# A change to a kernel

A Trainium2 kernel in raw Bass. Each change is traced through the code before it is run; then its result is given, and at the end why.

## The inputs

From the reference program:

~~~python
D_MODEL = 1024
BATCH = 1
SEQ = 1024
DEPTH = 2
GRID_W = 64
CTX_LEN = 256
HEAD_DIM = 64
ROPE_THETA = 10000.0
EPS = 1e-6
ATTN_SCALE = HEAD_DIM ** -0.5
Q_BLOCK = 128
ATT_WIDTH = D_MODEL // 2
ATT_HEADS = ATT_WIDTH // HEAD_DIM
ATT_KV_HEADS = ATT_HEADS // 4
ATT_GROUP = ATT_HEADS // ATT_KV_HEADS
ATT_KV_WIDTH = ATT_KV_HEADS * HEAD_DIM
POOL_WINDOWS = (2, 4, 8, 16)
POOL_WIDTH = D_MODEL // 4
POOL_GROUP_DIM = POOL_WIDTH // len(POOL_WINDOWS)
NA_WIDTH = D_MODEL // 4
NA_HEADS = NA_WIDTH // HEAD_DIM
NA_KH_MAX = 8
NA_KW = 16
MIX_WIDTH = ATT_WIDTH + POOL_WIDTH + NA_WIDTH
IN_SPLITS = (ATT_WIDTH, ATT_KV_WIDTH, ATT_KV_WIDTH, ATT_WIDTH,
             POOL_WIDTH, POOL_WIDTH,
             NA_WIDTH, NA_WIDTH, NA_WIDTH, NA_WIDTH)
IN_OFFSETS = tuple(int(o) for o in np.cumsum((0,) + IN_SPLITS))
IN_WIDTH = IN_OFFSETS[-1]
SPLIT_POINTS = IN_OFFSETS[1:-1]
DEPTH_2 = 1
CHUNK = 64
PLE_DIM = 256
FOX_HEADS = 8
FOX_HEAD_DIM = 64
RWKV_HEADS = 8
DECAY_LORA = 64
def setup_inputs(seed=0):
    out = dict(first_inputs(seed))
    for name, value in second_inputs(seed + 1).items():
        if name != "x":
            out[name + "_2"] = value
    return out
def setup_inputs(seed=0):
    import zlib
    import numpy as np
    out = dict(_drawn_inputs(seed))
    spreads = {}
    factors = {'att_q_gain': 8.0,
     'att_k_gain': 8.0,
     'pool_scale': 3.705,
     'na_q_gain': 8.0,
     'na_k_gain': 8.0,
     'na_rpb': 8.0,
     'k_k_2': 3.84,
     'gn_g_2': 4.255,
     'gn_b_2': 22.029,
     'g_ple_2': 200.0,
     'g_ffn_2': 3.304,
     'conv_b_2': 3.218,
     'p_2': 8.0,
     'w_ple_gate_2': 8.0,
     'w_ple_up_2': 8.0}
    for name, (base, spread) in spreads.items():
        noise = np.random.default_rng([zlib.crc32(name.encode()), seed]).standard_normal(out[name].shape)
        drawn = base * np.exp(spread * noise) if base else spread * noise
        out[name] = __import__('jax').numpy.asarray(drawn.astype(out[name].dtype))
    for name, factor in factors.items():
        out[name] = (out[name] * factor).astype(out[name].dtype)
    return out
~~~

## The kernel

This version passes the check below. Parts that the changes do not touch are left out, as marked.

~~~python
from contextlib import ExitStack
import concourse.bass as bass
import numpy as np
from concourse import mybir
ACT = mybir.ActivationFunctionType
ALU = mybir.AluOpType
AX_X = mybir.AxisListType.X
F32 = mybir.dt.float32
F32R = mybir.dt.float32r
P = 128
D = 1024
KD = D // P
SEQ = 1024
CTX = 256
TOK = SEQ + CTX
HD = 64
GRID_W = 64
ROWS = SEQ // GRID_W
DEPTH = 2
BANK = 512
# ... lines 21 to 28 left out
CHUNK = 64
D_FF = 2816
FF_TILES = D_FF // P
FOX_TILES = 4
C_LOW = 32
R_TILES = 4
R_ALL = 3 * R_TILES + 2
R_HEADS = 2 * R_TILES
N_CHUNKS = SEQ // CHUNK
# ... lines 38 to 77 left out
    for part in (0, C_LOW):
# ... lines 79 to 94 left out
class Counter:
    def __init__(self, eng, sem):
        self.eng, self.sem, self.n = eng, sem, 0
# ... lines 98 to 101 left out
class Program:
    def __init__(self, nc, ins, out, stack):
        self.nc, self.ins, self.out, self.stack = nc, ins, out, stack
        self.acc = stack.enter_context(nc.psum_tensor("acc", [P, 2, 3 * BANK], F32))
        self.aux = stack.enter_context(nc.psum_tensor("aux", [P, 2, BANK], F32))
        self.names = 0
        self.semaphores = []
    def sbuf(self, st, name, shape, dtype=F32, side="left"):
        self.names += 1
        return st.enter_context(self.nc.sbuf_tensor(f"{name}_{self.names}", shape, dtype, side=side))
    def alike(self, st, name, shape):
        with ExitStack() as before:
            plain = self.sbuf(before, name + "_plain", shape)
        return plain, self.sbuf(st, name, shape, F32R)
    def pair(self, st, name, shape, side="left"):
        return (self.sbuf(st, name + "_hi", shape, F32R, side), self.sbuf(st, name + "_lo", shape, F32R, side))
    def sem(self, name):
        self.names += 1
        self.semaphores.append(self.nc.alloc_semaphore(f"{name}_{self.names}"))
        return self.semaphores[-1]
# ... lines 122 to 126 left out
    for _ in range(times):
        pg.nc.tensor.matmul(bank[:, 0:P], pg.dense[:], pg.dense[:], start=True, stop=True)
def weight_tiles(w, col0=0):
    return lambda t: w[bass.ds(t + col0 // P, 1)].rearrange("t p k n -> p (t k) n")
def load(pg, pairs):
    loaded = pg.sem("operands_loaded")
# ... lines 133 to 138 left out
def full(ap):
    return ap.bitcast(F32)
class Weights:
    def __init__(self, pg, st, nk, ahead=None):
        self.ahead = ahead is not None
        if ahead:
            self.raw, self.hi, self.lo = ahead.raw, ahead.hi, ahead.lo
        else:
            self.raw = pg.sbuf(st, "weights", [P, 2, nk, P])
            self.hi, self.lo = pg.pair(st, "weights", [P, 2, nk, P])
        self.ones = pg.ones[:].to_broadcast([P, nk * P]).rearrange("p (k n) -> p k n", n=P)
        self.loaded = [pg.sem("weights_loaded") for _ in range(2)]
        self.rounded, self.parted = pg.sem("weights_rounded"), pg.sem("weights_parted")
        self.first_rounded = pg.sem("first_weights_rounded")
# ... lines 153 to 161 stand in the diff
        self.hi, self.lo = pg.pair(st, "weights", [P, 2, nk, P], side)
    def begin(self):
        self.loaded = [self.pg.sem("ahead_loaded") for _ in range(2)]
        self.rounded, self.parted = self.pg.sem("ahead_rounded"), self.pg.sem("ahead_parted")
        self.extra_loaded = self.pg.sem("ahead_extra")
    def fetch(self, queue):
        for b in range(2):
            queue.dma_start(self.raw[:, b], self.tiles(b)).then_inc(self.loaded[b], 16)
        for dst, src in self.extra:
            queue.dma_start(dst, src).then_inc(self.extra_loaded, 16)
        if self.extra:
            queue.wait_ge(self.extra_loaded, 16 * len(self.extra))
    def high(self, act, b):
        act.wait_ge(self.loaded[b], 16)
        self.pg.nc.scalar.copy(self.hi[:, b], self.raw[:, b]).then_inc(self.rounded, 1)
# ... lines 177 to 182 stand in the diff
        sp.sem_inc(w.loaded[1], 16)
    else:
# ... lines 185 to 195 left out
def part_first(nc, dve, w):
    if w.ahead:
        dve.sem_inc(w.half_parted, 1)
        dve.sem_inc(w.parted, 4)
        return
    dve.sem_inc(w.parted, 2)
    pieces = [(0, slice(0, w.half), w.half_loaded, w.half_parted), (0, slice(w.half, None), w.loaded[0], w.parted),
              (1, slice(0, None), w.loaded[1], w.parted)]
    for j, (b, ks, loaded, parted) in enumerate(pieces):
# ... lines 205 to 234 left out
def multiply(pg, pe, w, rhs, acc, chunks, nk, acc_ready, acc_free, n, turns=1, maker=None, beside=None):
    nc = pg.nc
    def product(b, c0, cn, kr):
        out, cols, k = acc[:, b, c0:c0 + cn], slice(c0, c0 + cn), kr
        hi, lo = rhs[b] if turns == 2 else rhs
# ... lines 240 to 264 left out
        for c0, cn in chunks:
# ... lines 266 to 297 left out
def gemm_store(pg, w_of, n, rhs, z, chunks, nk=KD, func=None, loads=()):
# ... lines 299 to 302 left out
        acc_ready, acc_free, loaded = pg.sem("acc_ready"), pg.sem("acc_free"), pg.sem("operands_loaded")
# ... lines 304 to 328 left out
def gemm_residual(pg, cn, w_of, n, rhs, x, parts, nk, store=None, squares=None, maker_in=None, beside_in=None, x_source=None, ahead=None, following=None, late=False):
# ... lines 330 to 332 left out
    with ExitStack() as st:
        w = Weights(pg, st, nk, ahead)
        maker = maker_in(st) if maker_in else None
# ... lines 336 to 338 left out
        n_here = n - 1 if late else n
# ... lines 340 to 345 left out
        with nc.Block() as block:
# ... lines 347 to 382 left out
            def _(pool):
# ... lines 384 to 386 left out
                part_weights(nc, pool, w, acc_ready, n)
# ... lines 388 to 394 stand in the diff
                if maker:
# ... lines 396 to 432 left out
            def _(act):
                for t in range(len(x_loaded)):
                    act.dma_start(x[:, t, :], x_source[:, t, :]).then_inc(x_loaded[t], 16)
# ... lines 436 to 438 left out
                for t in range(n_here if store is not None or squares else 0):
                    act.wait_ge(acc_free, t + 3)
                    if store is not None:
                        act.dma_start(store[:, t, :], x[:, t, 0:SEQ]).then_inc(stored, 16)
                    if squares:
# ... lines 444 to 446 left out
                    if beside and t >= 2:
# ... lines 448 to 453 stand in the diff
                if store is not None:
                    act.wait_ge(stored, 16 * n_here)
                if following:
                    act.wait_ge(following.rounded, 2)
class Norm:
    def __init__(self, pg, cn, x, h, gain, u, rstd_all):
        self.pg, self.cn, self.x, self.h, self.gain, self.u, self.rstd_all = pg, cn, x, h, gain, u, rstd_all
        self.spread = pg.sem("x_spread")
        self.kept, self.scaled, self.rounded = pg.sem("x_rstd"), pg.sem("x_scaled"), pg.sem("x_rounded")
        self.even_parted, self.odd_parted = pg.sem("even_parted"), pg.sem("odd_parted")
# ... lines 464 to 467 left out
    def ready(self, pe, k):
        if k % 2:
            pe.wait_ge(self.odd_parted, k // 2 + 1)
# ... lines 471 to 473 left out
        nc, pg = self.pg.nc, self.pg
# ... lines 475 to 480 left out
        nc, pg = self.pg.nc, self.pg
        hi, lo = self.h
# ... lines 483 to 489 left out
        hi, lo = self.h
# ... lines 491 to 495 left out
        hi, lo = self.h
# ... lines 497 to 507 left out
def part_tiles(pg, tiles, dst, loads=()):
    nc = pg.nc
    hi, lo = dst
    rounded, parted = pg.sem("rounded"), pg.sem("parted")
    loaded = pg.sem("operands_loaded")
# ... lines 513 to 530 left out
def head_norm(pg, cn, jobs, width, rope):
    nc, I = pg.nc, pg.ins
# ... lines 533 to 535 left out
    with ExitStack() as st:
# ... lines 537 to 542 left out
        loaded, sq_ready, sq_used = pg.sem("operands_loaded"), pg.sem("squares_ready"), pg.sem("squares_used")
        rms_ready, inverted, spread_ready, normed = pg.sem("rms_ready"), pg.sem("inverted"), pg.sem("spread_ready"), pg.sem("normed")
        rot_ready, rot_used, level_ready, done = pg.sem("rot_ready"), pg.sem("rot_used"), pg.sem("level_ready"), pg.sem("done")
        with nc.Block() as block:
# ... lines 547 to 589 left out
            def _(dve):
                dve.wait_ge(rms_ready, 1)
                nc.vector.reciprocal(rstd[:], rstd[:]).then_inc(inverted, 1)
                def scale(j):
                    z, gain = jobs[j]
# ... lines 595 to 597 left out
                def turn(j):
                    z, gain = jobs[j]
# ... lines 600 to 623 left out
class Pair:
    def __init__(self, q, maxima, blocks, v, k=None, keys=None, bias=None):
        self.q, self.k, self.keys, self.maxima, self.blocks, self.v, self.bias = q, k, keys, maxima, blocks, v, bias
def pair_attention(pg, cn, pairs, q_cols, totals, ring, first_idle, beside=None, mask=None, parts=None):
# ... lines 628 to 632 left out
    for p, pair in enumerate(pairs):
        first_exp.append(len(exps))
        for q0, qn, tiles in pair.blocks:
# ... lines 636 to 649 left out
    for b, (first, last, p, q0, qn) in enumerate(blocks):
        begin = 2 * (last + lag) + 3
# ... lines 652 to 686 left out
    for e, (p, blk, i, t, q0, qn, skip, masked) in enumerate(exps):
        whole = exps[blocks[blk][0] + 1][6] == 0
# ... lines 689 to 699 left out
    with ExitStack() as st:
# ... lines 701 to 714 left out
        out_copied, summed, inverted = pg.sem("out_copied"), pg.sem("summed"), pg.sem("inverted")
        spread, divided = pg.sem("spread"), pg.sem("divided")
        first_copied, part_rounded, parted = pg.sem("first_copied"), pg.sem("part_rounded"), pg.sem("parted")
# ... lines 718 to 734 left out
        with nc.Block() as block:
            @block.tensor
            def _(pe):
# ... lines 738 to 803 left out
                def sums(blk):
# ... lines 805 to 827 left out
            def _(act):
                def prep(p, i):
                    pair, b, cols = pairs[p], p % 2, slice(0, pairs[p].q.shape[-1])
# ... lines 831 to 875 left out
            def _(dve):
                def first_copies():
                    pair, cols, rows = pairs[0], slice(0, pairs[0].q.shape[-1]), halves[1]
# ... lines 879 to 883 left out
                def part_pair(p, hh):
                    pair, b, cols, rows, other = pairs[p], p % 2, slice(0, pairs[p].q.shape[-1]), halves[hh], halves[1 - hh]
# ... lines 886 to 910 left out
                def add(e):
                    dve.wait_ge(exp_done, per_exp * (e + 1))
                    if dve_before[e]:
                        former = max(d for d in dve_adds if d < e)
                        dve.wait_ge(pool_added, pool_before[former + 1])
                    nc.vector.tensor_tensor(beside, probs[:, (e - 1) % ring], probs[:, e % ring], ALU.add).then_inc(dve_added, 1)
# ... lines 917 to 983 left out
    nc, I = pg.nc, pg.ins
# ... lines 985 to 1002 left out
        turned, copied, rounded, rest_cleared = pg.sem("turned"), pg.sem("turn_copied"), pg.sem("keys_rounded"), pg.sem("rest_cleared")
# ... lines 1004 to 1100 left out
def neighbour_attention(pg, cn, units, v_of, pooling_in, ahead):
# ... lines 1102 to 1104 left out
    groups, by_dve, by_act, before = [], [], [], [0]
    for i, (p, qb, pieces, bias, tiles) in enumerate(units):
# ... lines 1107 to 1113 left out
    with ExitStack() as st:
# ... lines 1115 to 1117 left out
        ctx_max, neg_max, sums, inv_sums = (pg.sbuf(st, k, [P, 2, 2]) for k in ("ctx_max", "neg_max", "sums", "inv_sums"))
# ... lines 1119 to 1202 left out
                def copy(t):
                    i, hh, first, m = groups[t]
                    dve.wait_ge(turned, t + 1)
                    if i >= 2:
                        dve.wait_ge(out_ready, i - 1)
                    nc.vector.tensor_copy(probs_t[:, i % 2, hh, first:first + m], banks[t % 3][:, 0:m * P].rearrange("p (a n) -> p a n", n=P)).then_inc(dve_copied, 1)
# ... lines 1209 to 1233 left out
                def copy(t):
                    i, hh, first, m = groups[t]
                    act.wait_ge(turned, t + 1)
                    if i >= 2:
                        act.wait_ge(out_ready, i - 1)
                    nc.scalar.copy(probs_t[:, i % 2, hh, first:first + m], banks[t % 3][:, 0:m * P].rearrange("p (a n) -> p a n", n=P)).then_inc(act_copied, 1)
# ... lines 1240 to 1271 left out
class Modulation:
    def __init__(self, pg, cn, rows, l, mod, given, groups, slots, banks):
        self.pg, self.cn, self.rows, self.l, self.mod, self.groups, self.slots, self.banks = pg, cn, rows, l, mod, groups, slots, banks
        self.act_c, bias, gain, self.gains = given
        self.bias, self.gain = bias[:, l], gain[:, l]
        self.loaded = [pg.sem("weights_loaded") for _ in slots]
        self.acc_ready, self.copied, self.turned, self.added = pg.sem("mod_ready"), pg.sem("row_copied"), pg.sem("rows_turned"), pg.sem("mod_added")
        self.own = pg.sem("gains_made")
    def fetch(self, queue, i):
        n = len(self.slots)
        if i >= n:
            queue.wait_ge(self.acc_ready, i - n + 1)
        first = 4 * self.groups[i]
        tiles = self.pg.ins["w_mod"][self.l, first:first + 4].rearrange("t p k n -> p t k n")
        queue.dma_start(self.slots[i % n], tiles).then_inc(self.loaded[i % n], 16)
# ... lines 1287 to 1302 left out
    def add(self, dve, i):
        dve.wait_ge(self.turned, i + 1)
        first = 4 * self.groups[i]
        turned = self.banks[i % 2][:, P:2 * P].rearrange("p (c r) -> p c r", r=32)[:, :, 0:2]
        self.pg.nc.vector.tensor_tensor(self.mod[:, first:first + 4, :], turned, self.bias[:, first:first + 4].unsqueeze(2).to_broadcast([P, 4, 2]),
                                        ALU.add).then_inc(self.added, 1)
# ... lines 1309 to 1314 left out
def opening(pg, cn, x, scratch, mod, given, cond, weights):
    nc, I = pg.nc, pg.ins
    act_c, bias, gain, gains = given
    total, squares, _, rstd_all = scratch
    raw, w_hi, w_lo = weights
# ... lines 1320 to 1409 left out
class Pooling:
    def __init__(self, pg, st, l, z, out, parts):
        self.pg, self.l, self.z, self.out = pg, l, z, out
        self.parts, first = [], POOL_PAD
        for s0, n in parts:
            self.parts.append((s0, n, first))
            first += n + POOL_PAD
        self.end = first - POOL_PAD
        self.chunks = [(tile, c0, cw) for tile in range(2) for c0, cw in (BOTH if len(parts) == 2 else MAIN)]
        self.inv = pg.sbuf(st, "inv_count", [P, 2, TOK])
        self.wts = pg.sbuf(st, "pool_w", [P, 2, P])
        self.scale = pg.sbuf(st, "pool_scale", [P, 2])
        self.pad = [pg.sbuf(st, "padded", [P, 2, self.end + POOL_PAD]) for _ in range(2)]
        self.loaded, self.own, self.cleared, self.pooled = pg.sem("pool_loaded"), pg.sem("pool_step"), pg.sem("weights_cleared"), pg.sem("pooled")
        self.plan = [("clear", 0, 0), ("clear", 1, 0)]
        for tile in range(2):
            self.plan += [("copy", tile, part) for part in range(len(parts))]
            self.plan += [("level", tile, level) for level in range(2 * tile + 2)]
            self.plan += [("mean", tile, part) for part in range(len(parts))]
            self.plan += [("less", tile, part) for part in range(len(parts))]
    def sync(self, sp):
        I, l = self.pg.ins, self.l
# ... lines 1432 to 1437 left out
    def begin(self, pool):
        self.pg.nc.gpsimd.memset(self.wts[:], 0.0).then_inc(self.cleared, 1)
        self.step = Counter(pool, self.own)
    def advance(self, pool, first, last):
        g, z, step = self.pg.nc.gpsimd, self.z, self.step
        for kind, tile, i in self.plan[first:last]:
# ... lines 1444 to 1459 left out
            else:
# ... lines 1461 to 1465 left out
                else:
                    done = g.tensor_tensor(z[:, tile, s0:s0 + n], mid, z[:, tile, s0:s0 + n], ALU.subtract)
# ... lines 1468 to 1480 left out
    nc, I = pg.nc, pg.ins
    last = l == DEPTH - 1
    narrow = MAIN if last else BOTH
    tiles = [(t, mix[:, t], narrow if t < 4 else BOTH) for t in range(6)]
# ... lines 1485 to 1496 left out
        gain = (0 if j < 4 else 1) if j < 6 else (2 if j < 8 else 3)
# ... lines 1498 to 1529 left out
        raw, w_hi, w_lo = weights
        gains = pg.sbuf(st, "gains", [P, 4])
        ones = pg.ones[:].to_broadcast([P, KD * P]).rearrange("p (k n) -> p k n", n=P)
        hi, lo = h
        stage, _, cos, sin, rstd, turned, level, free = spare
# ... lines 1535 to 1537 left out
        loaded = [pg.sem("weights_loaded") for _ in range(2)]
        rounded, parted, small = pg.sem("weights_rounded"), pg.sem("weights_parted"), pg.sem("operands_loaded")
# ... lines 1540 to 1555 left out
                def fetch(j):
                    sp.dma_start(raw[:, j % 2], I["w_in"][l, tiles[j][0]]).then_inc(loaded[j % 2], 16)
# ... lines 1558 to 1734 left out
    def __init__(self, pg, tiles, dst, gate, gates_dram, loads):
        self.pg, self.tiles, self.h, self.gates_dram, self.loads = pg, tiles, dst, gates_dram, loads
        self.n, self.gate, self.ring = len(tiles), gate, gate.shape[1]
        self.gate_loaded = [pg.sem("gate_loaded") for _ in range(self.ring)]
        self.loaded, self.gated, self.rounded = pg.sem("operands_loaded"), pg.sem("gated"), pg.sem("rounded")
        self.even_parted, self.odd_parted = pg.sem("even_parted"), pg.sem("odd_parted")
# ... lines 1741 to 1762 left out
        hi, lo = self.h
# ... lines 1764 to 1767 left out
        hi, lo = self.h
# ... lines 1769 to 1773 left out
        hi, lo = self.h
# ... lines 1775 to 1781 left out
def first_block(pg, cn, x_dram, arena, square_parts, after):
    nc, I = pg.nc, pg.ins
    gates_dram = nc.dram_tensor("mixer_gates", (P, KD, TOK), F32, kind="Internal").ap()
# ... lines 1785 to 1849 left out
        pair_attention(pg, cn, [query_pair(p) for p in range(4)], SEQ + q_ctx * P, [by_head(5), total[:]], 4, 12 if last else 4, by_head(4))
    pg.end_section()
    ahead = Ahead(pg, early, KD, weight_tiles(pg.ins["w_out"][l]))
# ... lines 1853 to 1877 left out
    nk, n = KD + 2, KD
# ... lines 1879 to 1883 left out
        maker = maker_in([gate[:, 0], gate[:, 1]], rstd_all[:])
# ... lines 1885 to 1981 left out
    hi, lo = merged
    nk = FOX_TILES
# ... lines 1984 to 1989 left out
        summed, rounded, merged_parted = pg.sem("summed"), pg.sem("rounded"), pg.sem("merged_parted")
# ... lines 1991 to 2056 left out
        pair_attention(pg, cn, [forgetting_pair(p) for p in range(FOX_TILES)], SEQ,
                       [k[:, 0, :].rearrange("p (h n) -> p h n", h=2), total[:]], 3, 24, mask=causal[:, 1, :], parts=parts)
def branches(pg, cn, x, x_store, ahead, names, cols, ops, tail, end_decay, minus_c, drams):
    nc, I = pg.nc, pg.ins
# ... lines 2061 to 2117 left out
    part = lambda t, c: ops[:, t, c * BANK:(c + 1) * BANK]
    shift_index = lambda s: s - slot_of(first_shifted, 0)
    extra = [pg.acc[:, b, 2 * BANK:3 * BANK] for b in range(2)]
    with ExitStack() as st:
        hi, lo = pg.pair(st, "h", [P, KD, SEQ])
        raw_w = pg.sbuf(st, "weights", [P, 2, KD, P])
        pairs = [(ahead.hi, ahead.lo), pg.pair(st, "weights", [P, 2, KD, P])]
        w_hi, w_lo = pairs[1]
# ... lines 2126 to 2130 left out
        raw = pg.sbuf(st, "raw", [P, 1 + SEQ])
# ... lines 2132 to 2137 left out
        squares, last_square = tile(0), tile(2)
# ... lines 2139 to 2142 left out
        loaded = [pg.sem("weights_loaded") for _ in range(2)]
        rounded, parted, small = pg.sem("weights_rounded"), pg.sem("weights_parted"), pg.sem("operands_loaded")
# ... lines 2145 to 2161 left out
        logs_ready, summed, sums_turned, c_stored = pg.sem("logs_ready"), pg.sem("summed"), pg.sem("sums_turned"), pg.sem("c_stored")
        minus_kept = pg.sem("minus_kept")
        def product(out, j, k, c):
            b, at = j % 2, slice(c * BANK, (c + 1) * BANK)
            high, low = pairs[j >= 2]
# ... lines 2167 to 2175 left out
        with nc.Block() as block:
            @block.sync
            def _(sp):
                def fetch(j):
                    sp.dma_start(raw_w[:, j % 2], I[kinds[j][1]][kinds[j][2]]).then_inc(loaded[j % 2], 16)
# ... lines 2181 to 2543 left out
def rwkv_scan(pg, cn, z, a_in, b_in, end_decay, tail):
    nc, I = pg.nc, pg.ins
# ... lines 2546 to 2555 left out
    for t0 in range(0, n_tiles + 2, 2):
# ... lines 2557 to 2560 left out
        done, begun = 0, 0
# ... lines 2562 to 2569 left out
    for t, s, _ in order:
# ... lines 2571 to 2581 left out
    with ExitStack() as st:
# ... lines 2583 to 2599 left out
        loaded, made = pg.sem("masks_loaded"), pg.sem("inner_made")
# ... lines 2601 to 2609 left out
        def buffers(t):
            c = t % 2
            return levels_t[:, c], levels[:, c], invs[:, c], invs_t[:, c], gs[:, c], ps[:, c]
        with nc.Block() as block:
# ... lines 2614 to 2617 left out
            def _(pe):
# ... lines 2619 to 2692 left out
                def outer(t, ci, s):
                    n, b, rows = 2 * t + ci, t % 4, halves[ci]
                    pair = lambda ap, p: ap[:, p, n * CHUNK:(n + 1) * CHUNK]
# ... lines 2696 to 2858 left out
def rwkv_finish(pg, cn, z, cols, y, bonus_dram, parts, loads, minus_row, causal, c_parts):
    nc, I = pg.nc, pg.ins
    hi, lo = parts
    per_tile = SEQ // P
    with ExitStack() as st:
# ... lines 2864 to 2869 left out
        beside, c_loaded, rounded = pg.sem("attention_operands_loaded"), pg.sem("c_loaded"), pg.sem("operands_rounded")
        loaded, bonus_loaded, eps_made = pg.sem("operands_loaded"), pg.sem("bonus_loaded"), pg.sem("eps_made")
# ... lines 2872 to 2877 left out
        with nc.Block() as block:
# ... lines 2879 to 2954 left out
            def _(dve):
                tt, stt = nc.vector.tensor_tensor, nc.vector.scalar_tensor_tensor
                nc.vector.memset(eps[:], GN_EPS).then_inc(eps_made, 1)
                def low(p):
                    dve.wait_ge(y_rounded, p + 1)
                    tt(lo[:, p, :], bonus[:, p, :], full(hi[:, p, :]), ALU.subtract).then_inc(y_parted, 1)
# ... lines 2961 to 2964 left out
                tt(c_parts[C_LOW:C_LOW + 2 * FOX_TILES], c_sum, full(c_parts[0:2 * FOX_TILES]), ALU.subtract).then_inc(c_parted, 1)
# ... lines 2966 to 2969 left out
                for p in range(R_TILES):
# ... lines 2971 to 2978 left out
                    if p:
                        low(p - 1)
                low(R_TILES - 1)
                dve.wait_ge(c_parted, 1)
                dve.wait_ge(y_parted, R_TILES)
# ... lines 2984 to 2989 stand in the diff
        self.pg, self.hi, self.lo, self.sums, self.raws, self.first_made, self.n_clear = pg, hi, lo, sums, raws, first_made, n_clear
        self.loaded = [pg.sem("pair_loaded") for _ in raws]
        self.summed, self.rounded, self.parted = pg.sem("weight_sums"), pg.sem("weights_rounded"), pg.sem("weights_parted")
        self.made = pg.sem("products_made")
    def fetch(self, queue, i, tiles):
        n = len(self.raws)
        for dst, tile in zip(self.raws[i % n], tiles):
            queue.dma_start(dst, tile).then_inc(self.loaded[i % n], 16)
# ... lines 2998 to 3006 left out
    def add(self, pool, i):
        tt = self.pg.nc.gpsimd.tensor_tensor
        first, second = self.raws[i % len(self.raws)]
        a11, a12, a21, a22 = first[:, 0:HALF], first[:, HALF:], second[:, 0:HALF], second[:, HALF:]
        s1, s2, s3, s4 = (self.sums[:, s] for s in range(4))
        self.wait_loaded(pool, i)
        if i:
            pool.wait_ge(self.parted, SEVEN * i)
        tt(s1, a21, a22, ALU.add).then_inc(self.summed, 1)
        pool.wait_ge(self.summed, 4 * i + 1)
        tt(s2, s1, a11, ALU.subtract).then_inc(self.summed, 1)
        tt(s3, a11, a21, ALU.subtract).then_inc(self.summed, 1)
        pool.wait_ge(self.summed, 4 * i + 2)
        tt(s4, a12, s2, ALU.subtract).then_inc(self.summed, 1)
    def high(self, act, i, o):
        if i:
            act.wait_ge(self.made, SEVEN * (i - 1) + o + 1)
        elif o >= self.n_clear:
            act.wait_ge(self.first_made, 2)
        if LEFT[o][0] == "S":
            act.wait_ge(self.summed, 4 * i + int(LEFT[o][1]))
        else:
            self.wait_loaded(act, i)
        self.pg.nc.scalar.copy(self.hi[:, o], self.block(i, o)).then_inc(self.rounded, 1)
# ... lines 3031 to 3036 stand in the diff
        self.hi, self.lo, self.whole = operands
        self.spread, self.scaled, self.rounded = pg.sem("x_spread"), pg.sem("x_scaled"), pg.sem("x_rounded")
        self.even_parted, self.odd_parted = pg.sem("even_parted"), pg.sem("odd_parted")
        self.added, self.sum_rounded, self.sum_parted = pg.sem("x_sums"), pg.sem("sums_rounded"), pg.sem("sums_parted")
        self.sums = [RIGHT.index(name) for name in ("T2", "T1", "T3", "T4")]
        self.added_as = {"T1": 1, "T2": 2, "T3": 3, "T4": 4}
# ... lines 3043 to 3051 left out
        nc, pg = self.pg.nc, self.pg
# ... lines 3053 to 3077 left out
        nc, pg = self.pg.nc, self.pg
# ... lines 3079 to 3105 left out
class SevenSums:
    def __init__(self, pg, made, banks, held):
        self.pg, self.made, self.banks = pg, made, banks
        self.first, self.level, self.other = held
        self.first_kept, self.bank_free = pg.sem("first_kept"), pg.sem("bank_free")
# ... lines 3111 to 3120 left out
    def step(self, dve, i, o, dst):
        tt = self.pg.nc.vector.tensor_tensor
        done = (SEVEN - 1) * i + o - 1
        dve.wait_ge(self.made, SEVEN * i + o + 1)
# ... lines 3125 to 3130 left out
        elif o == 3:
            dve.wait_ge(self.bank_free, (SEVEN - 1) * i + 1)
# ... lines 3133 to 3138 left out
            op = tt(dst[1], self.other, bank, ALU.add)
        else:
            dve.wait_ge(self.bank_free, (SEVEN - 1) * i + 4)
            op = tt(dst[2], self.level, bank, ALU.add)
        op.then_inc(self.bank_free, 1)
def feed_forward(pg, cn, x, x_dram, g_dram, gain):
    nc, I = pg.nc, pg.ins
    w_up, w_down = I["w_up_2"], I["w_down_2"]
    parts = [(0, 7), (7, 7), (14, 8)]
    jobs = [(p0, n, t) for p0, n in parts for t in range(KD)]
    n_up, tail = FF_TILES, parts[-1][0]
# ... lines 3150 to 3164 stand in the diff
        conv, conv_b = [taps[:, j, :] for j in range(3)], taps[:, 3, :]
        taps_loaded = pg.sem("taps_loaded")
        x_flat = x[:].rearrange("p k n -> p (k n)")
        raws = [(raw_w[:, 0], raw_w[:, 1]), tuple(x[:, k, :].rearrange("p (k n) -> p k n", n=P) for k in (0, 1))]
        raw = [x_flat[:, HALF * SEQ + t * (2 + SEQ):HALF * SEQ + (t + 1) * (2 + SEQ)] for t in range(2)]
        u, u_gate = [more[0][:], x[:, KD - 1, :]], more[1][:]
        kept_sum = x_flat[:, 2 * SEQ:4 * SEQ].rearrange("p (j n) -> p j n", n=BANK)
# ... lines 3172 to 3178 stand in the diff
        ring = [held[:].rearrange("p a n -> p (a n)")[:, 0:SEQ], more[1][:]]
# ... lines 3180 to 3188 stand in the diff
        g_stored, g_loaded = [pg.sem("g_stored") for _ in range(2)], [pg.sem("g_loaded") for _ in range(2)]
        g_rounded, g_parted = pg.sem("g_rounded"), pg.sem("g_parted")
# ... lines 3191 to 3195 left out
        up_tiles = lambda i: [w_up[t] for t in (i, i + FF_TILES)]
        def wait_slot(eng, t):
            if t < n_slots:
                eng.wait_ge(w.made, SEVEN * final + t // 2 + 1)
            else:
                eng.wait_ge(d_made, KD * (1 if t - n_slots < parts[0][1] else 2))
# ... lines 3202 to 3213 stand in the diff
                    sp.wait_ge(gated, i + 1)
                    sp.dma_start(g_dram[:, i, :], u[i % 2]).then_inc(g_stored[i % 2], 16)
                def down_weights(q):
# ... lines 3217 to 3219 left out
                    sp.dma_start(raw_w[:, q % 2, 0:n], w_down[t, :, p0:p0 + n, :]).then_inc(d_loaded[q % 2], 16)
                def fetch_g(t):
# ... lines 3222 to 3224 left out
                    sp.dma_start(stage[t % 2], g_dram[:, t, :]).then_inc(g_loaded[t % 2], 16)
                def fetch_x(k):
                    sp.dma_start(x[:, k, :], x_dram[:, k, :]).then_inc(x_loaded[k], 16)
                for i in range(n_up - 2):
                    if i + 2 < n_pairs:
                        sp.wait_ge(w.parted, SEVEN * (i + 1))
# ... lines 3231 to 3259 left out
            def _(pe):
                def three(out, o, j, start, stop):
                    nc.tensor.matmul(out, w.hi[:, o, j, :], operands[0][:, o, j, :], start=start, stop=False)
                    nc.tensor.matmul(out, w.hi[:, o, j, :], operands[1][:, o, j, :], start=False, stop=False)
# ... lines 3264 to 3270 stand in the diff
                        for c in range(2):
                            out, hi, lo = first_banks[b][c], maker.half(operand_hi, k, c), maker.half(operand_lo, k, c)
                            nc.tensor.matmul(out, f_hi[:, b, k, :], hi, start=(k == 0), stop=False)
                            nc.tensor.matmul(out, f_hi[:, b, k, :], lo, start=False, stop=False)
                            mm = nc.tensor.matmul(out, f_lo[:, b, k, :], hi, start=False, stop=(k == KD - 1))
                        if k == KD - 1:
                            mm.then_inc(first_made, 1)
                for i in range(n_pairs):
                    for o in range(SEVEN):
                        pe.wait_ge(w.parted, SEVEN * i + o + 1)
                        if i:
                            post.wait_bank(pe, i, o)
                        else:
                            if 2 <= o < 6:
                                pe.wait_ge(first_copied, o // 2)
                            if o in maker.sums:
                                pe.wait_ge(maker.sum_parted, maker.sums.index(o) + 1)
# ... lines 3288 to 3292 left out
                for q, (p0, n, t) in enumerate(jobs):
# ... lines 3294 to 3296 left out
                    else:
                        pe.wait_ge(post.first_kept, n_pairs)
                        pe.wait_ge(post.bank_free, (SEVEN - 1) * final + (1, 4)[q])
# ... lines 3300 to 3312 left out
                    mm = nc.tensor.matmul(pg.aux[:, 0, t:t + 1], total[:, t * P:(t + 1) * P], cn["mean"][:, 0:1], start=True, stop=True)
# ... lines 3314 to 3326 stand in the diff
                    pool.wait_ge(d_loaded[b], 16 * (q // 2) + 16)
                    if q < 2:
                        pool.wait_ge(w.made, SEVEN * final + 2 * q + 2)
                    else:
                        pool.wait_ge(d_made, q - 1)
                    nc.gpsimd.tensor_tensor(d_hi[:, b, 0:n], raw_w[:, b, 0:n], ones[:, 0:n], ALU.mult).then_inc(d_rounded, 1)
                    pool.wait_ge(d_rounded, q + 1)
                    nc.gpsimd.tensor_tensor(d_lo[:, b, 0:n], raw_w[:, b, 0:n], full(d_hi[:, b, 0:n]), ALU.subtract).then_inc(d_parted, 1)
            @block.scalar
            def _(act):
# ... lines 3337 to 3340 left out
                def tap(i, t):
# ... lines 3342 to 3346 left out
                    else:
                        act.wait_ge(post.bank_free, (SEVEN - 1) * (i - 1) + (5, 6)[t])
# ... lines 3349 to 3352 left out
                    nc.scalar.activation((u[i % 2], u_gate)[t], raw[t][:, 1:SEQ + 1], ACT.Identity, scale=col(conv[1]), bias=col(conv_b)).then_inc(tapped, 1)
# ... lines 3354 to 3367 stand in the diff
                act.wait_ge(maker.added, 4)
                for b in range(2):
# ... lines 3370 to 3372 left out
                    w.high(act, 0, 3 + b)
# ... lines 3374 to 3402 left out
            def _(dve):
# ... lines 3404 to 3409 stand in the diff
                    dve.wait_ge(g_rounded, t + 1)
                    nc.vector.tensor_tensor(slots[1][:, t % n_slots, :], stage[t % 2], full(slots[0][:, t % n_slots, :]), ALU.subtract).then_inc(g_parted, 1)
# ... lines 3412 to 3429 left out
                for i in range(n_pairs):
# ... lines 3431 to 3435 left out
                    dve.wait_ge(post.bank_free, (SEVEN - 1) * (i + 1))
# ... lines 3437 to 3447 left out
                add_squares(KD - 1)
# ... lines 3449 to 3455 stand in the diff
    qk_dram, v_dram = dram("queries_keys_spill", (P, 2 * FOX_TILES, SEQ)), dram("values_spill", (P, SEQ // P, FOX_TILES * P))
    pg.c_dram = dram("forget_sums_spill", (2 * FOX_TILES, SEQ))
    with ExitStack() as st:
        gain = lambda name: (lambda k: cols[name][:, k:k + 1])
        with ExitStack() as join:
            with ExitStack() as mix:
                with ExitStack() as attended:
# ... lines 3463 to 3480 left out
                    fox_parts = pg.pair(join, "y_fox", [P, FOX_TILES, SEQ])
                    forgetting_attention(pg, cn, y_fox, k, v_tok, c_parts, minus_c, minus_row, causal, fox_parts)
                pg.end_section()
                merged = pg.pair(join, "merged", [P, KD, SEQ])
                ahead = Ahead(pg, join, KD, weight_tiles(I["w_out_2"]))
# ... lines 3486 to 3492 stand in the diff
        h = pg.pair(st, "h", [P, KD, SEQ])
        norm = lambda u, rstd_all: Norm(pg, cn, xT, h, gain("g_ple_2"), u, rstd_all)
        gemm_gated_residual(pg, weight_tiles(I["w_ple_gate_2"]), weight_tiles(I["w_ple_up_2"]), I["p_2"], h, xT, pg.out, norm)
# ... lines 3496 to 3502 left out
def build(nc, ins, out):
    with ExitStack() as stack:
# ... lines 3505 to 3512 left out
        cn["head_mean"] = full(cn["head_mean_r"][:])
        x_dram = nc.dram_tensor("x_between", (P, KD, SEQ), F32, kind="Internal").ap()
        names = ("g_mix_2", "g_ffn_2", "g_ple_2", "w0_2", "a0_2", "k_k_2", "k_a_2", "r_k_2", "gn_g_2", "gn_b_2", "mu_shift_2")
        cols = {k: pg.sbuf(stack, k, list(ins[k].shape)) for k in names}
        minus_c, end_decay = pg.sbuf(stack, "minus_c", [P, SEQ // P, 2 * FOX_TILES]), pg.sbuf(stack, "end_decay", [P, R_TILES, N_CHUNKS])
# ... lines 3518 to 3523 stand in the diff
        turning = ExitStack()
# ... lines 3525 to 3543 left out
        begun = ExitStack()
# ... lines 3545 to 3551 stand in the diff
        "r_k_2", "gn_g_2", "gn_b_2", "w_o_fox_2", "w_o_rwkv_2", "w_out_2", "g_ffn_2", "w_up_2", "conv_w_2",
        "conv_b_2", "w_down_2", "g_ple_2", "w_ple_gate_2", "w_ple_up_2"]
_TOKENS = ("x", "ctx", "p_2")
_COLUMNS = ("c", "c_ctx", "norm_gain", "b_mod", "pool_scale", "g_mix_2", "w0_2", "a0_2", "k_k_2", "k_a_2", "r_k_2",
            "gn_g_2", "gn_b_2", "g_ffn_2", "conv_w_2", "conv_b_2", "g_ple_2", "mu_shift_2")
# ... lines 3557 to 3563 left out
def lay_out(name, a):
# ... lines 3565 to 3578 left out
    if name == "na_rpb":
        side = GRID_W - 1 - (a.shape[-1] // 2)
        return np.pad(a, ((0, 0), (0, 0), (0, 0), (side, side)))
    return a
def kernel(**inputs):
# ... lines 3584 to 3596 left out
    ins = {name: nc.dram_tensor(f"in_{name}", a.shape, mybir.dt.from_np(a.dtype), kind="ExternalInput").ap()
# ... lines 3598 to 3602 left out
~~~

## The check

Each version is built for the chip and then run in the instruction-level simulator with its race detector on. The run must end, and the outputs must be finite and agree with the reference within bounds. A version can fail by a data race, a semaphore race, a deadlock, NaN or inf, wrong values, a read of memory that it has not written, or a refusal by the build. The simulator fills memory that was never written with NaN and refuses most reads of bytes that still belong to an earlier tile.

## Change 1, to the kernel above

~~~diff
--- before.py
+++ after.py
@@ -153,9 +153,12 @@
         self.half = nk // 2
         self.half_loaded, self.half_parted = pg.sem("half_loaded"), pg.sem("half_parted")
 class Ahead:
-    def __init__(self, pg, st, nk, tiles, raw=None, side="left", extra=()):
+    def __init__(self, pg, st, nk, tiles, raw=None, side="left", extra=(), parts=None):
         self.pg, self.tiles, self.extra = pg, tiles, extra
         self.raw = pg.sbuf(st, "weights", [P, 2, nk, P]) if raw is None else raw
+        if parts:
+            self.hi, self.lo = parts
+            return
         if side == "right":
             with ExitStack() as over:
                 self.plain = pg.sbuf(over, "after_weights", [P, 4 * nk * P], side=side)
@@ -177,6 +180,10 @@
     def low(self, pool, b):
         pool.wait_ge(self.rounded, b + 1)
         self.pg.nc.gpsimd.tensor_tensor(self.lo[:, b], self.raw[:, b], full(self.hi[:, b]), ALU.subtract).then_inc(self.parted, 1)
+    def last_high(self, act):
+        pass
+    def last_low(self, pool):
+        pool.wait_ge(self.parted, 2)
 def stream_weights(sp, tile_of, w, n):
     if w.ahead:
         sp.sem_inc(w.loaded[0], 16)
@@ -388,7 +395,7 @@
                 if following:
                     for b in range(2):
                         following.low(pool, b)
-                    pool.wait_ge(following.parted, 2)
+                    following.last_low(pool)
             @block.vector
             def _(dve):
                 dve.sem_inc(acc_free, 2)
@@ -448,6 +455,8 @@
                         beside.keep(act, t - 2)
                     if following and t in (4, 5):
                         following.high(act, t - 4)
+                    if following and t == n_here - 2:
+                        following.last_high(act)
                 if squares and not late:
                     act.wait_ge(mean_ready, 1)
                     nc.scalar.activation(pg.rstd[:, 0:width // P], pg.aux[:, 0, 0:width // P], ACT.Sqrt, bias=cn["eps"][:]).then_inc(rms_ready, 1)
@@ -2984,6 +2993,7 @@
 LEFT = ("A11", "S2", "A12", "S1", "S3", "S4", "A22")
 RIGHT = ("B11", "T2", "B21", "T1", "T3", "B22", "T4")
 SEVEN = len(LEFT)
+EARLY = 3
 HALF = KD // 2
 class SevenWeights:
     def __init__(self, pg, hi, lo, sums, raws, first_made, n_clear):
@@ -3031,6 +3041,38 @@
     def low(self, pool, i, o):
         pool.wait_ge(self.rounded, SEVEN * i + o + 1)
         self.pg.nc.gpsimd.tensor_tensor(self.lo[:, o], self.block(i, o), full(self.hi[:, o]), ALU.subtract).then_inc(self.parted, 1)
+def up_buffers(pg, st):
+    shape = [P, SEVEN, HALF, P]
+    plain, w_hi = pg.alike(st, "weights_hi", shape)
+    w_lo = pg.sbuf(st, "weights_lo", shape, F32R)
+    shape = [P, SEVEN, HALF, BANK]
+    operand_hi = pg.sbuf(st, "operand_hi", shape, F32R)
+    whole, operand_lo = pg.alike(st, "operand_lo", shape)
+    sums = pg.sbuf(st, "weight_sums", [P, 4, HALF, P])
+    return plain, (w_hi, w_lo), (operand_hi, operand_lo, whole), sums, pg.sbuf(st, "weights", [P, 2, KD, P])
+def first_tiles(part):
+    return part[:].rearrange("p o j n -> p (o j n)")[:, EARLY * HALF * P:].rearrange("p (b k n) -> p b k n", b=2, n=P)
+class FirstUp(Ahead):
+    def __init__(self, pg, st, buffers, tiles):
+        _, self.w_parts, _, self.sums, self.raw_w = buffers
+        super().__init__(pg, st, KD, lambda b: tiles(0)[b], parts=[first_tiles(part) for part in self.w_parts])
+        self.pair_tiles = tiles(1)
+    def begin(self):
+        super().begin()
+        self.pair = SevenWeights(self.pg, *self.w_parts, self.sums, [(self.raw_w[:, 0], self.raw_w[:, 1])], None, SEVEN)
+    def fetch(self, queue):
+        super().fetch(queue)
+        self.pair.fetch(queue, 0, self.pair_tiles)
+    def last_high(self, act):
+        for o in range(EARLY):
+            self.pair.high(act, 0, o)
+    def last_low(self, pool):
+        self.pair.add(pool, 0)
+        for o in range(EARLY):
+            self.pair.low(pool, 0, o)
+        super().last_low(pool)
+        pool.wait_ge(self.pair.summed, 4)
+        pool.wait_ge(self.pair.parted, EARLY)
 class SevenNorm:
     def __init__(self, pg, cn, x, operands, gain, kept_sum, first_made):
         self.pg, self.cn, self.x, self.gain, self.kept_sum, self.first_made = pg, cn, x, gain, kept_sum, first_made
@@ -3150,15 +3192,8 @@
     n_pairs = n_up - 1
     final = n_pairs - 1
     with ExitStack() as st:
-        shape = [P, SEVEN, HALF, BANK]
-        operand_hi = pg.sbuf(st, "operand_hi", shape, F32R)
-        whole, operand_lo = pg.alike(st, "operand_lo", shape)
+        plain, w_parts, (operand_hi, operand_lo, whole), sums, raw_w = up_buffers(pg, st)
         operands = (operand_hi, operand_lo)
-        shape = [P, SEVEN, HALF, P]
-        plain, w_hi = pg.alike(st, "weights_hi", shape)
-        w_parts = (w_hi, pg.sbuf(st, "weights_lo", shape, F32R))
-        sums = pg.sbuf(st, "weight_sums", [P, 4, HALF, P])
-        raw_w = pg.sbuf(st, "weights", [P, 2, KD, P])
         held = pg.sbuf(st, "held", [P, 3, BANK])
         more = [pg.sbuf(st, "more", [P, SEQ]) for _ in range(2)]
         taps = pg.sbuf(st, "conv_w_and_b", [P, 4, 2 * FF_TILES])
@@ -3172,7 +3207,7 @@
         slots = [op[:].rearrange("p o j n -> p (o j n)").rearrange("p (s n) -> p s n", n=SEQ) for op in operands]
         n_slots = 2 * SEVEN
         d_hi, d_lo = (part[:].rearrange("p o j n -> p (o j n)")[:, 0:2 * KD * P].rearrange("p (b k n) -> p b k n", b=2, n=P) for part in w_parts)
-        f_hi, f_lo = (part[:].rearrange("p o j n -> p (o j n)")[:, 3 * HALF * P:].rearrange("p (b k n) -> p b k n", b=2, n=P) for part in w_parts)
+        f_hi, f_lo = (first_tiles(part) for part in w_parts)
         sums_flat = sums[:].rearrange("p s j n -> p (s j n)")
         stage = [sums_flat[:, 0:SEQ], sums_flat[:, SEQ:]]
         total = plain[:].rearrange("p o j n -> p (o j n)")[:, 2 * KD * P:2 * KD * P + SEQ]
@@ -3180,9 +3215,8 @@
         ones = pg.ones[:].to_broadcast([P, KD * P]).rearrange("p (k n) -> p k n", n=P)
         banks = [pg.acc[:, b // 3, b % 3 * BANK:(b % 3 + 1) * BANK] for b in range(6)] + [pg.aux[:, 1, :]]
         first_banks = [(banks[2], banks[3]), (banks[4], banks[5])]
-        first_loaded, first_rounded, first_parted = [pg.sem("first_loaded") for _ in range(2)], pg.sem("first_rounded"), pg.sem("first_parted")
         first_made, first_copied = pg.sem("first_made"), pg.sem("first_copied")
-        w = SevenWeights(pg, w_parts[0], w_parts[1], sums, raws, first_made, 3)
+        w = SevenWeights(pg, w_parts[0], w_parts[1], sums, raws, first_made, EARLY)
         maker = SevenNorm(pg, cn, x, (operand_hi, operand_lo, whole), gain, kept_sum, first_made)
         post = SevenSums(pg, w.made, banks, [held[:, a, :] for a in range(3)])
         tapped, cleared, conv_done, gelu_done, gated = pg.sem("tapped"), pg.sem("cleared"), pg.sem("conv_done"), pg.sem("gelu_done"), pg.sem("gated")
@@ -3202,12 +3236,9 @@
         with nc.Block() as block:
             @block.sync
             def _(sp):
-                for b, tile in enumerate(up_tiles(0)):
-                    sp.dma_start(raw_w[:, b], tile).then_inc(first_loaded[b], 16)
+                sp.sem_inc(w.loaded[0], 32)
                 for j, source in enumerate([I["conv_w_2"][j] for j in range(3)] + [I["conv_b_2"]]):
                     sp.dma_start(taps[:, j, :], source).then_inc(taps_loaded, 16)
-                sp.wait_ge(first_parted, 2)
-                w.fetch(sp, 0, up_tiles(1))
                 sp.wait_ge(maker.added, 4)
                 w.fetch(sp, 1, up_tiles(2))
                 def store(i):
@@ -3264,7 +3295,6 @@
                     return nc.tensor.matmul(out, w.lo[:, o, j, :], operands[0][:, o, j, :], start=False, stop=stop)
                 maker.tensor(pe)
                 keep_busy(pg, pg.acc[:, 0], 22)
-                pe.wait_ge(first_parted, 2)
                 for k in range(KD):
                     maker.ready(pe, k)
                     for b in range(2):
@@ -3314,13 +3344,13 @@
                 mm.then_inc(mean_ready, 1)
             @block.gpsimd
             def _(pool):
-                for b in range(2):
-                    pool.wait_ge(first_rounded, b + 1)
-                    nc.gpsimd.tensor_tensor(f_lo[:, b], raw_w[:, b], full(f_hi[:, b]), ALU.subtract).then_inc(first_parted, 1)
+                pool.sem_inc(w.summed, 4)
+                pool.sem_inc(w.parted, EARLY)
                 maker.gpsimd(pool)
                 for i in range(n_pairs):
-                    w.add(pool, i)
-                    for o in range(SEVEN):
+                    if i:
+                        w.add(pool, i)
+                    for o in range(0 if i else EARLY, SEVEN):
                         w.low(pool, i, o)
                 for q, (p0, n, t) in enumerate(jobs):
                     b = q % 2
@@ -3354,14 +3384,9 @@
                 def gelu(i):
                     act.wait_ge(conv_done, 4 * i + 2)
                     nc.scalar.activation(u[i % 2], u[i % 2], ACT.Gelu_apprx_tanh).then_inc(gelu_done, 1)
-                for b in range(2):
-                    act.wait_ge(first_loaded[b], 16)
-                    nc.scalar.copy(f_hi[:, b], raw_w[:, b]).then_inc(first_rounded, 1)
+                act.sem_inc(w.rounded, EARLY)
                 maker.scalar(act)
-                w.high(act, 0, 0)
                 maker.round_sum(act, 0)
-                w.high(act, 0, 1)
-                w.high(act, 0, 2)
                 maker.round_sum(act, 1)
                 maker.round_sum(act, 2)
                 act.wait_ge(first_made, 2)
@@ -3404,6 +3429,7 @@
                 maker.vector(dve)
                 maker.sums_by_vector(dve)
                 stt = nc.vector.scalar_tensor_tensor
+                dve.wait_ge(maker.odd_parted, HALF)
                 for t in range(2):
                     nc.vector.memset(raw[t][:, 0:2], 0.0).then_inc(cleared, 1)
                 def part_g(t):
@@ -3449,7 +3475,7 @@
                 dve.wait_ge(rms_ready, 1)
                 nc.vector.reciprocal(pg.rstd[:, 0:SEQ // P], pg.rstd[:, 0:SEQ // P]).then_inc(inverted, 1)
                 dve.wait_ge(inverted, 1)
-def second_block(pg, cn, x_dram, names, cols, minus_c, end_decay, arena, hold, started):
+def second_block(pg, cn, x_dram, names, cols, minus_c, end_decay, arena, hold, up_early, started):
     nc, I = pg.nc, pg.ins
     dram = lambda name, shape: nc.dram_tensor(name, shape, F32, kind="Internal").ap()
     gates_dram, bonus_dram = dram("gates_spill", (P, 2 * KD, SEQ)), dram("bonus_spill", (P, R_TILES, SEQ))
@@ -3486,7 +3512,8 @@
                 gemm_merge(pg, w_rwkv, w_fox, (y_rwkv, fox_parts), gates_dram, merged, ahead)
             xT = pg.sbuf(st, "xT", [P, KD, SEQ], side="right")
             squares = pg.sbuf(join, "squares", [P, 3, SEQ])
-            gemm_residual(pg, cn, weight_tiles(I["w_out_2"]), KD, merged, xT, [(0, SEQ, None)], KD, store=x_dram, squares=[squares[:, b] for b in range(3)], x_source=x_dram, ahead=ahead)
+            first_up = FirstUp(pg, join, up_early, lambda i: [I["w_up_2"][t] for t in (i, i + FF_TILES)])
+            gemm_residual(pg, cn, weight_tiles(I["w_out_2"]), KD, merged, xT, [(0, SEQ, None)], KD, store=x_dram, squares=[squares[:, b] for b in range(3)], x_source=x_dram, ahead=ahead, following=first_up)
         pg.end_section()
         feed_forward(pg, cn, xT, x_dram, dram("feed_forward_spill", (P, FF_TILES, SEQ)), gain("g_ffn_2"))
         pg.end_section()
@@ -3518,6 +3545,8 @@
         pg.rstd = pg.sbuf(stack, "rstd_by_token", [P, TOK // P])
         hold = ExitStack()
         with ExitStack() as over:
+            up_early = up_buffers(pg, over)
+        with ExitStack() as over:
             pg.sbuf(over, "ahead_of_squares", [P, 14 * TOK + 3 * BANK])
             square_parts = pg.sbuf(over, "square_parts", [P, 2, BANK], F32R)
         arena = pg.sbuf(hold, "arena", [P, 24 * D])
@@ -3545,7 +3574,7 @@
         after = lambda raw: Ahead(pg, begun, KD, weight_tiles(ins["w_fox"], 2 * FOX_TILES * P), raw, "right", [(cols["g_mix_2"][:], ins["g_mix_2"])])
         started = first_block(pg, cn, x_dram, arena, square_parts, after)
         turning.close()
-        second_block(pg, cn, x_dram, names, cols, minus_c, end_decay, arena, hold, (started, begun))
+        second_block(pg, cn, x_dram, names, cols, minus_c, end_decay, arena, hold, up_early, (started, begun))
 _INS = ["x", "c", "ctx", "c_ctx", "norm_gain", "w_mod", "b_mod", "w_in", "att_q_gain", "att_k_gain", "pool_w",
         "pool_scale", "na_q_gain", "na_k_gain", "na_rpb", "w_out", "p_2", "g_mix_2", "b_f_2", "g_qnorm_2",
         "g_knorm_2", "mu_shift_2", "w_decay_up_2", "w0_2", "w_aaa_up_2", "a0_2", "w_gate_up_2", "k_k_2", "k_a_2",
~~~

### Trace

1. The hunks, in order.
 - `Ahead` gains `parts`, which returns early with given hi/lo, and `last_high`/`last_low`.
 - `gemm_residual`: the pool block calls `following.last_low`; ACT calls `last_high` at `t == n_here - 2`.
 - `EARLY = 3`, `up_buffers`, `first_tiles` and `FirstUp` are new.
 - `feed_forward`: buffers come from `up_buffers`. `first_loaded/rounded/parted` and their loops are removed. Presets go to `w.loaded[0]`, `w.summed`, `w.parted`, `w.rounded`. The PE wait on `first_parted` goes. DVE gains a wait on `odd_parted`.
 - `second_block` builds `first_up` and passes it as `following`.
 - `build` takes `up_early` from a stack that is closed at once.

2. Names and shapes. `up_buffers` returns five items: plain, (w_hi, w_lo), three operands, sums, raw. `FirstUp` unpacks five with the same order. `SevenWeights(self.pg, *self.w_parts, self.sums, [...], None, SEVEN)` fills pg, hi, lo, sums, raws, first_made, n_clear. With `i` = 0 and `n_clear` = 7 the branch `elif o >= self.n_clear` is never taken for o = 0..2, so `first_made` = None is not touched. The early return in `Ahead.__init__` comes after `raw` is set, and of the buffers `high`, `low` and `fetch` use only raw, hi, lo and those in extra. `first_tiles` starts at 3·4·128 = 1536 of 3584 elements and leaves 2048 = 2·8·128. Products 0..2 fill elements 0..1535. The two parts are disjoint.

3. Do the early addresses collide with live tiles in `gemm_residual`? From the common base, w_hi is bytes 0 to 14336, w_lo to 28672, operand_hi to 86016, operand_lo to 143360, sums to 151552, raw_w to 159744. In `join` the printed allocations are `fox_parts` 32768, `merged` 65536, `ahead` 24576, `squares` 12288, and the new raw 8192: together 143360. That is exactly where sums begins. If `fox_parts` lies at the base, w_hi/w_lo cover only `fox_parts`, whose last reader is `gemm_merge`, before `gemm_residual`, and sums/raw_w lie past every join tile. The allocations at 3463 to 3480, which would confirm the base, are left out; the exact fit supports the placement. Borrowing addresses from a closed stack already serves `square_parts`.

4. Does `feed_forward` get the same addresses? It calls the same `up_buffers` first in its own stack, `join` is closed by then, and `xT` is on the right side. `plain` and w_hi now come first, in both calls. The sizes in `feed_forward` are the same tiles reordered, so its space total is unchanged.

5. Run the ACT/pool handshake in `gemm_residual`, with n_here = 8. ACT at t = 4 and 5 does `following.high`, waiting `loaded[b]` 16. At t = 6 it has passed `act.wait_ge(acc_free, t + 3)` = 9; DVE starts that semaphore at 2, so tiles 0..6 are consumed. `last_high`: o = 0 (A11) waits the pair load; o = 1 (S2) waits `summed` 2; o = 2 (A12) waits the load again. The pool, after `part_weights`, runs `low` 0 and 1 (rounded 1, 2, already given), then `add`.

6. Could ACT's wait on `summed` close a cycle with the pool? Two weight slots mean tile 7 is parted once tile 5 has been multiplied, and at t = 6 tile 6 has already been consumed. The pool therefore reaches `add` without anything from ACT after t = 5. `add` with i = 0 waits only the load and its own sums; the lows come after all four sums and wait `rounded` 1, 2, 3. ACT's o = 1 needs sums already issued before any low. No cycle appears. The fetch call lies in a left-out line, but `super().fetch` followed by `pair.fetch` has no semaphore wait in it, as `extra` is empty.

7. Does everything finish before the section ends? The pool waits `parted` 2, `pair.summed` 4, `pair.parted` 3, and the last of these implies the three ACT copies. ACT waits `following.rounded` 2. Nothing new stays in flight at the block's end. For the other users of `following`, `last_high` is a no-op and the base `last_low` is the old wait.

8. Presets in `feed_forward`. `w.loaded[0]` gets 32, equal to two DMAs of 16 in `SevenWeights.fetch`; fetch 2, which uses that semaphore next, follows a wait for `w.parted` 7. `summed` 4: `add(1)` waits 5, after its own first sum. `rounded` 3: `low(0, 3)` waits 4, met by `high(0, 3)`. `parted` 3 plus lows 3..6 gives 7, which `add(1)` and the SP loop require. PE's waits 1..3 pass on the preset, with data from the earlier section; 4 needs a real low. Each count fits.

9. Is raw_w still holding pair 1 when late products need it? `raws[0]` is the same raw_w pair; `high(0, 3..6)` reads it or the sums, and the next fetch into it waits for `parted` 7. High 3 onward still waits `first_made` 2 before overwriting the first tiles in w_hi. The matching lows follow those highs, so w_lo is covered too.

10. Removed waits. PE's `first_parted` guarded f_lo, now complete one section earlier. SP's wait protected raw_w before pair 1 replaced tile 0; tile 0 now uses its own raw in `join`, so raw_w has only pair 1. ACT's deleted highs 0..2 are the early ones.

11. Can the faster start expose a write over x? The memsets write `raw[t][:, 0:2]`, at x elements 4096 and 5122, in tiles 4 and 5, which `maker` reads. The added `dve.wait_ge(maker.odd_parted, HALF)` asks for 4; `ready` waits `k // 2 + 1` = 4 at k = 7, so the value is reachable and nothing in the maker needs the memset. It covers the odd tiles. Which engine parts the even ones is left out, and so is what orders them before the memset. `fetch(sp, 1)` into x tiles 0 and 1 keeps its `maker.added` 4.

12. Operand legality: ACT copies SBUF to SBUF, and the pool subtracts in SBUF only, with the same helper calls as before. No PSUM bank gains an accessor.

13. Weighing. No printed line yields a deadlock, a wrong count or an unwritten read. The riskiest new access is the write into w_hi, sums and raw_w during `gemm_residual`, closed in print by the 143360 byte match and `join` holding only the dead `fox_parts` below. A remaining doubt is a race on x near the memsets or an unseen tile at those addresses. The forecast is a pass.

Verdict before the run: it passes the check (chance of passing: 77 in 100).

### Result

The version read memory that it had not written, or went out of bounds.

~~~text
RuntimeError: Attempt to read data for sbuf tensor weights_hi_628 (id: 189) accessed memory that's potentially conflicting with
  - weights_hi_24 (line 111, 
~~~

## Trying a fix

The message, cut after its first conflicting tile, refuses a read through `weights_hi_628` of bytes that belong to `weights_hi_24`. `build` makes `up_early`; `FirstUp` writes its `w_hi` through `high` and `last_high` during `gemm_residual`. `feed_forward` then calls `up_buffers` again, and PE reads `f_hi` through that second tensor, which nobody has written. Number 628 is likely this tensor. Equal addresses, which step 4 checked, do not hand over ownership. The change's `up_buffers(pg, st)` line there sets it off. The same slip awaits `weights_lo`, `sums` and `raw_w`, whose contents also cross the sections. A repair must read through the writing tensors while keeping their space reserved, so all five items come from `up_early`; copying or refetching would undo the early work.

~~~diff
--- before.py
+++ after.py
@@ -3184,5 +3184,5 @@
             op = tt(dst[2], self.level, bank, ALU.add)
         op.then_inc(self.bank_free, 1)
-def feed_forward(pg, cn, x, x_dram, g_dram, gain):
+def feed_forward(pg, cn, x, x_dram, g_dram, gain, up_early):
     nc, I = pg.nc, pg.ins
     w_up, w_down = I["w_up_2"], I["w_down_2"]
@@ -3193,5 +3193,6 @@
     final = n_pairs - 1
     with ExitStack() as st:
-        plain, w_parts, (operand_hi, operand_lo, whole), sums, raw_w = up_buffers(pg, st)
+        up_buffers(pg, st)
+        plain, w_parts, (operand_hi, operand_lo, whole), sums, raw_w = up_early
         operands = (operand_hi, operand_lo)
         held = pg.sbuf(st, "held", [P, 3, BANK])
@@ -3516,5 +3517,5 @@
             gemm_residual(pg, cn, weight_tiles(I["w_out_2"]), KD, merged, xT, [(0, SEQ, None)], KD, store=x_dram, squares=[squares[:, b] for b in range(3)], x_source=x_dram, ahead=ahead, following=first_up)
         pg.end_section()
-        feed_forward(pg, cn, xT, x_dram, dram("feed_forward_spill", (P, FF_TILES, SEQ)), gain("g_ffn_2"))
+        feed_forward(pg, cn, xT, x_dram, dram("feed_forward_spill", (P, FF_TILES, SEQ)), gain("g_ffn_2"), up_early)
         pg.end_section()
         h = pg.pair(st, "h", [P, KD, SEQ])
~~~

Every early write and later read now names the same tensor, so ownership matches for both weight parts, the sums and the raw pair. The second `up_buffers` only reserves space; the total and all counts stay. The risk is a different base in the two stacks, which would lay `up_early` over `held` or `more`; the left-out allocations hide it, though the 143360 byte fit speaks against it. A race on x, hidden so far, is the other. A pass is likely. Chance of passing: 83 in 100.

The patched version passed the check.

The run confirms that reading through the handles of `up_early` ends the refusal; it does not isolate the wait on `odd_parted`, and the patched version was not run on a chip. If both allocations start at one base, a guess at left-out lines, the program does the same as before and only the check is quiet. Nothing is given up. "copying or refetching would undo the early work" is false of a copy, which keeps the early fetch.

## Why change 1 failed

The rule is the check's: most reads of bytes that still belong to an earlier tile are refused, this one among them, even if the values are right. Before the change, `feed_forward` fetched and rounded the first tiles itself, so `f_hi` and `raw_w` were written and read through its own tensors. A chip knows addresses and no tile names, so likely only the checker objects (not run on a chip).

The trace in hindsight. Step 4 stopped short: "Does `feed_forward` get the same addresses? It calls the same `up_buffers` first in its own stack". It asked only about addresses and took equal addresses as enough. The first read's owner was never compared with the writer's owner. Two printed calls of `up_buffers`, the new tensor that `sbuf` makes each time, and the stated refusal of bytes "that still belong to an earlier tile" showed it.

Step 8 repeats the slip with "with data from the earlier section". Step 9 repeats it with "`raws[0]` is the same raw_w pair": `FirstUp` fetched pair 1 into the `raw_w` of `up_early`, while `feed_forward` read its own new `raw_w` and `sums`. Step 10 names f_lo as complete although `feed_forward`'s f_lo was a different tensor. Step 13's "No printed line yields a deadlock, a wrong count or an unwritten read" is therefore false.

Step 3's precedent of `square_parts` holds for borrowing addresses but does not cover a second tensor: there the one handle is passed on, to `first_block`, while `second_block` handed `up_early` only to `FirstUp`. The byte sums of step 3 recount correctly. Step 11 is not shown false: the patched version keeps the same DVE wait and memsets.

To carry over. When a change fills buffers in one section for use in a later one, check that the reader uses the tensor that the writer used, or a view of it; under this checker a second allocation at the same addresses does not inherit the ownership of the data, and most reads through it are refused.
